# Two-layer modulated mixer with cached attention, rotary positions and RMS norms

A Trainium2 kernel in raw Bass, and a series of changes to it. Each change is traced through the code, then its result is given.

The kernel runs two layers over 1152 token columns, held as eight 128-partition tiles in `xy` and worked in three chunks of 384 columns. Each layer walks `STEPS` of input products, with attention units and transposes placed between them, and then 24 `OUT_STEPS` that add the gated products to the residual. Every input and output product splits weights and activations into high and low parts and accumulates three matmuls for each `k` in PSUM. SyncE loads weights and modulation rows, ScalarE makes high halves and squares, GpSimd makes low halves and bias tables, and VectorE does the arithmetic, including `rsqrt` by three Newton rounds. Within a block, order between engines, and between dependent VectorE instructions, comes from explicit semaphores counted by increments and `wait_ge`.

## The inputs

The reference program's inputs, by name, type and shape:

~~~text
x_prompt: float32 [1, 128, 1024]
x_sample: float32 [1, 1024, 1024]
cache_c_k: float32 [1, 2, 128, 2, 64]
cache_c_v: float32 [1, 2, 128, 2, 64]
cache_d_k: float32 [1, 2, 128, 4, 64]
cache_d_v: float32 [1, 2, 128, 4, 64]
c: float32 [1, 1024]
c_ctx: float32 [1024]
norm_g: float32 [2, 1024]
w_mod: float32 [2, 1024, 3072]
b_mod: float32 [2, 3072]
w_in: float32 [2, 1024, 3584]
w_out: float32 [2, 1024, 1024]
w_s: float32 [2, 4, 128, 128]
b_s: float32 [2, 4, 128]
w_conv: float32 [2, 3, 256]
sink: float32 [2, 4]
rpb: float32 [2, 4, 15, 31]
final_g: float32 [1024]
~~~

## The kernel

This version passes the check below. Parts that the changes do not touch are left out, as marked.

~~~python
from collections import namedtuple
from contextlib import ExitStack
import numpy as np
import concourse.bass as bass
from concourse import mybir
F32 = mybir.dt.float32
F32R = mybir.dt.float32r
I32 = mybir.dt.int32
ALU = mybir.AluOpType
ACT = mybir.ActivationFunctionType
AX_X = mybir.AxisListType.X
P = 128
D_MODEL = 1024
DEPTH = 2
SEQ = 128
DEC_SEQ = 1024
T = DEC_SEQ + SEQ
KT = D_MODEL // P
CH = 384
NCH = T // CH
TT = T // P
LT = DEC_SEQ // P
GRID_W = 64
ROWS = DEC_SEQ // GRID_W
WIN_R = 8
WIN_C = 16
HEAD_DIM = 64
EPS = 1e-6
NEG = -1e30
SCALE = HEAD_DIM ** -0.5
ROPE_BASE = 10000.0
TILES = [("ck", 0), ("cv", 0), ("cq", 0), ("cz", 0), ("cq", 1), ("cz", 1),
# ... lines 33 to 36 left out
N_IN = len(TILES)
NO = {x: n for n, x in enumerate(TILES)}
N_TILES = N_IN + KT
STEPS = [(n, c) for c in range(NCH) for n in range(2)] + [(n, c) for n in range(2, N_IN) for c in range(NCH)]
OUT_STEPS = [(f, c) for f in range(KT) for c in range(2)] + [(f, 2) for f in range(KT)]
OUT_0 = len(STEPS)
N_W = N_IN + 2 * KT
COLUMNS = {"au": 0, "av": 256, "az": 512, "bb": 768, "bc": 1024, "bh": 1280, "bz": 1536, "cq": 1792,
           "ck": 2048, "cv": 2176, "cz": 2304, "dq": 2560, "dk": 2816, "dv": 3072, "dz": 3328}
C_HEADS = (0, 2, 1, 3)
COPIED = ("av", "bc", "cq", "ck", "cv", "dv", "dk", "dq")
RSQRT_MAGIC = 0x5F3759DF
QR, QC = 8, 16
KR, KC = QR + WIN_R // 2, 2 * WIN_C
BLK_R = P // KC
N_CG = GRID_W // QC
N_BLK = ROWS // BLK_R
BIAS_CLASS = (0, 1, 1, 2)
N_CLASS = 3
TABLES = 4
S_W = P + KR * KC
PROBS = 4
assert S_W == 512
def d_keys(i):
    rg, cg = divmod(i, N_CG)
    return (0, ROWS - KR)[rg], min(max(cg * QC - WIN_C // 2, 0), GRID_W - KC)
GROUPS = (("C", 0), ("C", 1), ("D", 0), ("D", 1))
UNITS = [(mixer, i, t, r) for mixer, t in GROUPS for i in range(LT + 1) for r in range(2)]
NU = len(UNITS)
GROUP_U = 2 * (LT + 1)
GROUP_P = LT + 1
def bias_table(u):
    _, i, t, r = UNITS[u]
    rg, cg = divmod(i, N_CG)
    return (((t * 2 + rg) * N_CLASS + BIAS_CLASS[cg]) * 2) + r
N_TABLES = 4 * 2 * N_CLASS
READERS = [[u for u in range(NU) if UNITS[u][0] == "D" and UNITS[u][1] < LT and bias_table(u) == m]
           for m in range(N_TABLES)]
def build(nc, xT, cond, w_mod, b_mod, norm_g, final_g, w_tiles, w_sT, b_s, w_conv, sink, rpb,
          cckT, ccv, cdkT, cdv, ident_c, rope_c, band_c, row_c, col_c, yT, sckT, scvT, sdkT, sdvT):
    with ExitStack() as ctx:
        def sb(name, shape, dt=F32):
            return ctx.enter_context(nc.sbuf_tensor(name, shape, dt))
        def sem(name):
            return ctx.enter_context(nc.semaphore(name))
        x_kept = nc.dram_tensor("x_kept", [P, KT, T], F32, kind="Internal").ap()
# ... lines 83 to 107 left out
        psum = ctx.enter_context(nc.psum_tensor("psum", [P, 8, 512], F32))
        qC, kC, qD, kD = (lambda t: slots[:, t]), slots[:, 2], (lambda t: slots[:, 4 + t]), (lambda t: slots[:, 6 + t])
        vC = slots[:, 3].rearrange("p (t d) -> p t d", t=TT)
        vA = slots[:, 8:10].rearrange("p a n -> p (a n)").rearrange("p (t d) -> p t d", t=TT)
        def vD(t):
            at = slots[:, 0:2] if t else slots[:, 8:10]
            return at.rearrange("p a n -> p (a n)").rearrange("p (b d) -> p b d", d=P)
        V_CTX, V_CACHE = N_CG * N_BLK, N_CG * N_BLK + 1
        flat_prob = prob[:, :, :].rearrange("p a n -> p (a n)")
        flat_table = table[:, :, :].rearrange("p a n -> p (a n)")
        flat_raw = w_raw[:, 1].rearrange("p k n -> p (k n)")
        squares = flat_prob[:, 0:T]
        band = flat_raw[:, 0:4 * P]
        bs = flat_raw[:, 0:2 * P].rearrange("p (j n) -> p j n", j=2)
        wsT = flat_raw[:, 4 * P:8 * P].rearrange("p (h n) -> p h n", h=4)
        cos_t = flat_table[:, 0:DEC_SEQ]
        sin_t = flat_table[:, DEC_SEQ:2 * DEC_SEQ]
        swapped = slots[:, 9, 0:DEC_SEQ]
        x_new = slots[:, 0:2]
        BANK_A = 6
        LAT, CTX = slice(0, DEC_SEQ), slice(DEC_SEQ, T)
        def chunks(ap):
            return ap.rearrange("p (c n) -> p c n", c=NCH)
        diag = slots[:, 8].rearrange("p (t n) -> p t n", t=TT)
        RSTD_BANK = 3
        rstd_all = slots[:, 2]
        def norm_sums(tiles):
            for t in tiles:
                last = nc.tensor.matmul(psum[:, BANK_A, t:t + 1], squares[:, t * P:(t + 1) * P], ones[:, 0:1],
                                        start=True, stop=True)
            return last
        def norm_spread(pe, signals):
            diag_ready, rstd_ready = signals
            for t in range(TT):
                pe.wait_ge(diag_ready, t + 1)
                nc.tensor.matmul(psum[:, RSTD_BANK + t // 3, (t % 3) * P:(t % 3 + 1) * P], ones[:, :], diag[:, t],
                                 start=True, stop=True).then_inc(rstd_ready, 1)
        def rsqrt(own, settle, out, v, s0, s1):
            own(nc.vector.tensor_scalar(s0.bitcast(I32), v.bitcast(I32), 1, None, ALU.arith_shift_right))
            settle()
            own(nc.vector.tensor_scalar(out.bitcast(I32), s0.bitcast(I32), -1, RSQRT_MAGIC, ALU.mult, ALU.add))
            settle()
            for _ in range(3):
                own(nc.vector.scalar_tensor_tensor(s0, out, -0.5, out, ALU.mult, ALU.mult))
                settle()
                own(nc.vector.tensor_tensor(s1, s0, v, ALU.mult))
                settle()
                own(nc.vector.scalar_tensor_tensor(out, s1, 1.5, out, ALU.add, ALU.mult))
                settle()
        def norm_rsqrt(own, settle, lo, hi):
            ms, rstd = small[:, 0, lo:hi], small[:, 1, lo:hi]
            own(nc.vector.tensor_scalar(ms, psum[:, BANK_A, lo:hi], 1.0 / D_MODEL, EPS, ALU.mult, ALU.add))
            settle()
            rsqrt(own, settle, rstd, ms, small[:, 2, lo:hi], small[:, 3, lo:hi])
        def norm_dve(dve, own, settle, signals):
            diag_ready, _ = signals
            norm_rsqrt(own, settle, 0, TT)
            for t in range(TT):
                nc.vector.tensor_scalar(diag[:, t], ident[:, :], small[:, 1, t:t + 1], None, ALU.mult
                                        ).then_inc(diag_ready, 1)
        consts_in = sem("consts_in")
# ... lines 169 to 198 left out
        RAW = (w_raw[:, 0], w_raw[:, 1], flat_table[:, 0:D_MODEL].rearrange("p (k n) -> p k n", k=KT),
               flat_table[:, D_MODEL:2 * D_MODEL].rearrange("p (k n) -> p k n", k=KT))
        def raw_at(w):
            return (1 if w == 1 else 0) if w < N_IN else (w - N_IN) % 4
        def loads_until(layer, w):
            return sum(raw_at(v) == raw_at(w) for v in [*range(N_W)] * layer + [*range(w + 1)])
        def halves_until(layer, w):
            return 2 * (N_W * layer + w)
        def w_halves(w):
            return ((0, 4), (4, 8)) if w < N_IN else ((4, 8), (0, 4))
        def load_weights(sp, layer, w):
            s = signals[layer]
            loaded = (s.w_loaded0, s.w_loaded1, s.w_loaded2, s.w_loaded3)[raw_at(w)]
            sp.dma_start(RAW[raw_at(w)], w_tiles[layer, w if w < N_TILES else w - KT]).then_inc(loaded, 16)
        def high_half(act, layer, w):
            s = signals[layer]
            loaded = (s.w_loaded0, s.w_loaded1, s.w_loaded2, s.w_loaded3)[raw_at(w)]
            act.wait_ge(loaded, 16 * loads_until(layer, w))
            for a, b in w_halves(w):
                nc.scalar.copy(w_hi[:, w % 2, a:b], RAW[raw_at(w)][:, a:b]).then_inc(s.hi_ready, 1)
        def low_half(pool, layer, w):
            s = signals[layer]
            for i, (a, b) in enumerate(w_halves(w)):
                pool.wait_ge(s.hi_ready, halves_until(layer, w) + i + 1)
                nc.gpsimd.tensor_tensor(w_lo[:, w % 2, a:b], RAW[raw_at(w)][:, a:b], w_hi[:, w % 2, a:b],
                                        ALU.subtract).then_inc(s.lo_ready, 1)
        stage = slots[:, :, :].rearrange("p a n -> p (a n)")
        MOD_W = 2 * D_MODEL
# ... lines 227 to 234 left out
        CONSTS = 7
        with nc.Block() as block:
            @block.sync
            def _(sp):
# ... lines 239 to 245 left out
                for k in range(KT):
                    sp.dma_start(xy[:, k], xT[k]).then_inc(x_in, 16)
                for n in range(KT):
                    if n >= 3:
# ... lines 250 to 256 left out
            def _(act):
                act.wait_ge(consts_in, 16 * CONSTS)
                nc.scalar.activation(tanh_c, cond_sb, ACT.Tanh, scale=0.5).then_inc(cond_tanh, 1)
                act.wait_ge(x_in, 16 * KT)
                nc.scalar.activation(squares, xy[:, 0], ACT.Square).then_inc(x_squared, 1)
                for k in range(1, KT):
                    if k > 2:
                        act.wait_ge(squares_added, k - 2)
                    nc.scalar.activation(square_of(k), xy[:, k], ACT.Square).then_inc(x_squared, 1)
                high_half(act, 0, 0)
                high_half(act, 0, 1)
            @block.gpsimd
            def _(pool):
                low_half(pool, 0, 0)
                low_half(pool, 0, 1)
            @block.tensor
            def _(pe):
                pe.wait_ge(cond_ready, 1)
                for k in range(KT):
# ... lines 276 to 282 left out
                    if k == 3:
                        pe.wait_ge(pro_ones, 1)
                        pe.wait_ge(squares_added, KT - 1)
                        norm_sums(range(TT)).then_inc(pro_sums, 1)
                    if k == 5:
                        norm_spread(pe, pro_norm)
# ... lines 289 to 294 left out
            def _(dve):
                step = [0]
                def own(ins):
                    ins.then_inc(pro_step, 1)
                    step[0] += 1
                def settle():
                    dve.wait_ge(pro_step, step[0])
                own(nc.vector.memset(silu_c, 0.0))
                nc.vector.memset(ones[:, :], 1.0).then_inc(pro_ones, 1)
                dve.wait_ge(cond_tanh, 1)
                settle()
                own(nc.vector.scalar_tensor_tensor(tanh_c, tanh_c, 1.0, cond_sb, ALU.add, ALU.mult))
                settle()
                nc.vector.tensor_scalar(silu_c[:, :, 0:2], tanh_c, 0.5, None, ALU.mult).then_inc(cond_ready, 1)
                nc.vector.tensor_scalar(silu[:, :, :], tanh_c, 0.5, None, ALU.mult).then_inc(gate_start, 1)
                for k in range(1, KT):
                    dve.wait_ge(x_squared, k + 1)
                    if k > 1:
                        dve.wait_ge(squares_added, k - 1)
                    nc.vector.tensor_tensor(squares, squares, square_of(k), ALU.add).then_inc(squares_added, 1)
                dve.wait_ge(pro_sums, 1)
                norm_dve(dve, own, settle, pro_norm)
# ... lines 317 to 331 left out
        PARTS = ((LAT, 0), (CTX, 1))
        def pieces(c):
            if c < NCH - 1:
                return [(slice(c * CH, (c + 1) * CH), 0)]
            return [(slice(c * CH, DEC_SEQ), 0), (CTX, 1)]
        def cols_of(c):
            return slice(c * CH, (c + 1) * CH)
        def c_keys(i):
            return [(i + d, at) for d, at in ((-1, 0), (0, P), (1, 3 * P)) if 0 <= i + d < LT]
        def base(u):
            return P if (UNITS[u][0] == "C" and UNITS[u][1] == 0) else 0
        def grid(ap):
            return ap[:, LAT].rearrange("p (r c) -> p r c", c=GRID_W)
        def queries(u):
            mixer, i, t, r = UNITS[u]
            half = slice(64 * r, 64 * r + 64)
            return (qC if mixer == "C" else qD)(t)[half, i * P:(i + 1) * P]
# ... lines 349 to 360 left out
        def unit_width(u):
            return sum(w for _, _, w in score_pieces(u))
# ... lines 363 to 376 left out
        BLOCKS = [len(unit_values(u)) for u in range(NU)]
        BANK_S, BANK_T, BANK_O = 3, 5, 7
        MISC = slice(P, 4 * P)
        LAYER_IN = 5
        LAST = DEPTH - 1
# ... lines 382 to 384 left out
        MOD_AT = [8, 10, 11, 13, 14, 16, 17, 18] + [23, 24, 25, 26, 28, 29, 30, 31] + [37, 38, 39, 40, 41, 42, 44, 45]
        SUM_AT = {20: (0, 0), 22: (0, 1), 33: (1, 0), 35: (1, 1), 52: (2, 0), 54: (2, 1)}
        TURN_MOD_AT = {21: (0, 0), 23: (0, 1), 34: (1, 0), 36: (1, 1), 53: (2, 0), 55: (2, 1)}
        def mod_at(layer, g):
            if g not in (MOD_AT[KT:2 * KT] if layer == LAST else MOD_AT):
                return None
            return 3 * KT + MOD_AT.index(g) - KT if layer == LAST else MOD_AT.index(g)
        def of_third(layer, g, table):
            if g not in table or (layer == LAST and table[g][0] != 1):
                return None
            return (3 if layer == LAST else table[g][0]), table[g][1]
        def sum_at(layer, g):
            return of_third(layer, g, SUM_AT)
        def turn_mod_at(layer, g):
            return of_third(layer, g, TURN_MOD_AT)
        S_AT = {12 + p: p for p in range(18)} | {31 + p: 18 + p for p in range(9)} | {43 + p: 27 + p for p in range(9)}
        T_AT = {s + 2: p for s, p in S_AT.items()}
        V_AT = {s + 3: p for s, p in S_AT.items()}
        S_STEP = {p: s for s, p in S_AT.items()}
        CV_AT = {7 + q: q for q in range(3)}
        DV_AT = {25 + j: (0, j) for j in range(6)} | {37 + j: (1, j) for j in range(6)}
        AV_AT = {46 + q: q for q in range(6)}
        MIX_AT = {56 + q: q for q in range(6)}
        ROPE_AT = {6: 0, 9: 1, 15: 2}
        ROPED = (slots[:, 2, LAT], slots[:, 0, LAT], slots[:, 1, LAT])
        ROPE_TILE = (NO["ck", 0], NO["cq", 0], NO["cq", 1])
# ... lines 411 to 416 left out
        def v_group(t, q):
            return slots[:, dv_pair[t][q // 2], (q % 2) * 512:(q % 2) * 512 + 512]
        def v_source(t, n):
            if n == V_CTX:
                return slots[:, dv_pair[t][0], CTX]
            return v_group(t, n // N_BLK)[:, (n % N_BLK) * P:(n % N_BLK + 1) * P]
        V_GROUPS = [range(3 * j, min(3 * j + 3, V_CTX + 1)) for j in range(6)]
        Y_ORDER = [4, 5, 6, 7, 2, 3, 0, 1]
        DONE = {at: g + 1 for g, at in enumerate(STEPS)}
        N_STEPS = OUT_0 + len(OUT_STEPS)
        ENDS = ([DONE[n, NCH - 1] - 1 for n in range(N_IN)] + [OUT_0 + 2 * f + 1 for f in range(KT)]
                + [OUT_0 + 2 * KT + f for f in range(KT)])
        HIGH_AT = {w: ENDS[w - 2] for w in range(2, N_W)}
        OUT_W = [N_IN + f + (KT if c == 2 else 0) for f, c in OUT_STEPS]
        N_SPLIT = 2 * KT
        MAKE_AT = {17: (0, 3), 18: (3, 6), 19: (6, 9), 20: (9, 12), 21: (12, 15), 22: (15, 16)}
        SPREAD = (5, 7, 6)
        SCALED = ((3, 4, 6), (5, 7))
        def rstd_at(layer, c):
            return rstd_all[:, cols_of(c)] if layer == 0 else psum[:, SPREAD[c], 0:CH]
        def scaled_at(layer, c, k):
            if layer == 0:
                return slots[:, 3 + k, cols_of(c)]
            banks = SCALED[c == 2]
            return psum[:, banks[(KT * c + k) % len(banks)], 0:CH]
        def part_of(c, cols):
            return slice(cols.start - c * CH, cols.stop - c * CH)
        def squares_in(st):
            return sum(f > 0 for f, _ in OUT_STEPS[:st + 1])
        def square_at(f, c):
            return slots[:, 9 + f % 2, cols_of(c)]
        def read_count(n):
            return 1 if n == 0 else n
        def part_read(s, eng, n, c=NCH - 1):
            eng.wait_ge((s.free0, s.free1, s.free2)[c], read_count(n))
        def sync_layer(sp, layer):
            s = signals[layer]
            def load_mod(g):
                j, k = divmod(g, KT)
                if g >= 2:
                    sp.wait_ge(s.mod_used, g - 1)
                rows = (w_mod[layer, k * P:(k + 1) * P, MOD_W:] if j % 3 == 0
                        else w_mod[1, k * P:(k + 1) * P, (j - 1) * D_MODEL:j * D_MODEL])
                sp.dma_start(mod_rows[g % 2], rows).then_inc((s.mod_in0, s.mod_in1)[g % 2], 16)
            def load_table(m):
                if m >= TABLES:
                    sp.wait_ge(s.biased, READERS[m - TABLES][-1] + 1)
                sp.dma_start(table[:, m % TABLES, P:S_W], rpb[layer, m]
                             ).then_inc((s.bias_in0, s.bias_in1, s.bias_in2, s.bias_in3)[m % TABLES], 16)
            def load_vectors(to):
                sp.dma_start(conv_w[:, :, :], w_conv[to]).then_inc(signals[to].layer_in, 16)
                sp.dma_start(sinks[:, :], sink[to]).then_inc(signals[to].layer_in, 16)
                sp.dma_start(ck_c[:, :], cckT[to]).then_inc(signals[to].layer_in, 16)
                sp.dma_start(cv_c[:, :], ccv[to]).then_inc(signals[to].layer_in, 16)
                sp.dma_start(ck_d[:, :, :], cdkT[to]).then_inc(signals[to].layer_in, 16)
            def load_rope(to):
                sp.dma_start(flat_table[:, 0:2 * DEC_SEQ], rope_c).then_inc(signals[to].rope_in, 16)
            def load_x(f, part):
                cols = slice(0, 2 * CH) if part == 0 else cols_of(2)
                src = xT[f, :, cols] if layer == 0 else x_kept[:, f, cols]
                sp.dma_start(x_new[:, f % 2, cols], src).then_inc(
                    (s.x_loaded0, s.x_loaded1, s.x_loaded2, s.x_loaded3)[2 * part + f % 2], 16)
            def load_ring(g):
                for w in range(N_IN + 4, N_W):
                    if HIGH_AT[w - 4] == g:
                        sp.wait_ge(s.lo_ready, halves_until(layer, w - 3))
                        load_weights(sp, layer, w)
# ... lines 484 to 492 left out
            for g in range(OUT_0):
# ... lines 494 to 498 left out
                if g == 5:
                    sp.wait_ge(s.chunk_done, 5)
                    sp.dma_start(vD(0)[:, V_CACHE], cdv[layer, :, 0, :]).then_inc(s.cache0_in, 16)
                    if layer > 0:
                        sp.wait_ge(signals[layer - 1].x_saved, 16 * 2 * KT)
                    for at in range(2):
                        load_mod(3 * KT * layer + at)
# ... lines 506 to 516 left out
                        load_table(m)
                if g == 70:
                    sp.wait_ge(s.mix_read, 6)
                    load_weights(sp, layer, N_IN + 1)
                    sp.wait_ge(s.biased, NU)
                    load_weights(sp, layer, N_IN + 2)
                    load_weights(sp, layer, N_IN + 3)
                if g == 76:
                    sp.wait_ge(s.values_ready, NU // 2)
                    for f in range(2):
                        load_x(f, 0)
                        load_x(f, 1)
                at = mod_at(layer, g - 1)
                if at is not None and at + 2 < 3 * KT + KT * layer:
                    load_mod(at + 2)
            for st, (f, c) in enumerate(OUT_STEPS):
                g = OUT_0 + st
                load_ring(g)
                if layer < LAST and st == 2:
                    sp.wait_ge(s.bc_used, 2)
                    load_vectors(layer + 1)
                if layer < LAST and st in (19, 20):
                    sp.wait_ge(s.lo_ready, halves_until(layer, N_W - 3 + st - 19))
                    load_weights(sp, layer + 1, st - 19)
                if layer < LAST and st == 22:
                    sp.wait_ge(s.lo_ready, halves_until(layer, N_W))
                    load_rope(layer + 1)
                if c > 0:
                    sp.wait_ge(s.x_chunk, st + 1)
                    if f + 2 < KT:
                        load_x(f + 2, c - 1)
                    if layer < LAST:
                        cols = slice(0, 2 * CH) if c == 1 else cols_of(2)
                        sp.dma_start(x_kept[:, f, cols], xy[:, f, cols]).then_inc(s.x_saved, 16)
        def pool_layer(pool, layer, step):
            s = signals[layer]
            def own(ins):
                ins.then_inc(s.pool_step, 1)
                step[0] += 1
            def settle():
                pool.wait_ge(s.pool_step, step[0])
            def make_table(m):
                tab = table[:, m % TABLES, P:S_W].rearrange("p (r c) -> p r c", c=KC)
                rg, cls = m // (2 * N_CLASS) % 2, m // 2 % N_CLASS
                rows = row_mask[:, rg, :].rearrange("p (r o) -> p r o", o=1).broadcast_to([P, KR, KC])
                cols = col_mask[:, cls:cls + 1, :].broadcast_to([P, KR, KC])
                pool.wait_ge((s.bias_in0, s.bias_in1, s.bias_in2, s.bias_in3)[m % TABLES], 16 * (m // TABLES + 1 + N_TABLES // TABLES * layer))
                own(nc.gpsimd.tensor_tensor(tab, rows, tab, ALU.subtract))
                settle()
                nc.gpsimd.tensor_tensor(tab, tab, cols, ALU.add).then_inc(s.bias_ready, 1)
            table_at = {m: S_STEP[READERS[m - TABLES][-1] // 2] for m in range(TABLES, N_TABLES)}
            for g in range(N_STEPS):
# ... lines 569 to 571 left out
                if g in ROPE_AT:
                    j = ROPE_AT[g]
                    pool.wait_ge(s.swap_ready, j + 1)
                    if j == 0:
                        pool.wait_ge(s.rope_in, 16 * (layer + 1))
                    nc.gpsimd.tensor_tensor(ROPED[j], ROPED[j], cos_t, ALU.mult).then_inc(s.cos_ready, 1)
                if g == 19:
                    pool.wait_ge(s.rope_ready, 3)
                    nc.gpsimd.memset(table[:, :, 0:P], 0.0).then_inc(s.zeros_put, 1)
                    for m in range(TABLES):
                        make_table(m)
                for m, at in table_at.items():
                    if at == g:
                        make_table(m)
                if layer < LAST and g >= N_STEPS - 2:
                    low_half(pool, layer + 1, g - (N_STEPS - 2))
        def scalar_layer(act, layer):
            s = signals[layer]
            def make_high(to, c, k):
                act.wait_ge(signals[to].scaled, KT * c + k + 1)
                for cols, cnd in pieces(c):
                    last = nc.scalar.activation(h_hi[:, k, cols], scaled_at(to, c, k)[:, part_of(c, cols)], ACT.Identity,
                                                bias=mods[:, to, k, cnd:cnd + 1])
                last.then_inc(signals[to].h_hi_ready, 1)
            def copy_part(n, c):
# ... lines 597 to 641 left out
                if part == "dq":
# ... lines 643 to 654 left out
                    return
                nc.scalar.mul(dst[:, cols], psum[:, bank, 0:CH], scale).then_inc(signal, 1)
                if c == NCH - 1 and part in ("ck", "cv", "dk"):
                    if n == 1:
# ... lines 659 to 661 left out
                    out = {"ck": sckT[layer], "cv": scvT[layer], "dk": sdkT[layer, t]}[part]
                    act.dma_start(out, dst[:, CTX]).then_inc(s.k_out if part == "dk" else s.c_out, 16)
            def tanh_part(n, c):
                part, t = TILES[n]
# ... lines 666 to 691 left out
            def copy_probs(u):
                n = BLOCKS[u]
                act.wait_ge(s.turned, u + 1)
                if u >= 2:
                    act.wait_ge(s.values_ready, u // 2)
                nc.scalar.copy(probT[:, u % 2, 0:n * P], psum[:, BANK_T + u % 2, 0:n * P]).then_inc(s.copied, 1)
# ... lines 698 to 725 left out
            def y_high(c):
                act.wait_ge(s.chunk_done, OUT_0 - 3 + c + 1)
                for k in Y_ORDER:
                    if k >= 4:
# ... lines 730 to 732 left out
                    else:
                        part_read(s, act, NO["au", k], c)
                    nc.scalar.copy(h_hi[:, k, cols_of(c)], xy[:, k, cols_of(c)]).then_inc(s.y_hi_ready, 1)
            if layer == 0:
                for c in range(NCH):
                    nc.scalar.copy(rstd_all[:, cols_of(c)], psum[:, RSTD_BANK + c, 0:CH]).then_inc(pro_copied, 1)
                for c in range(NCH):
                    for k in range(KT):
# ... lines 741 to 744 left out
            for g, (n, c) in enumerate(STEPS):
# ... lines 746 to 760 left out
                natural(g + 1)
                if g >= OUT_0 - 3:
                    y_high(g - (OUT_0 - 3))
            for st, (f, c) in enumerate(OUT_STEPS):
                g = OUT_0 + st
                for w in range(2, N_W):
                    if HIGH_AT[w] == g:
                        act.wait_ge(s.chunk_done, g + 1)
                        high_half(act, layer, w)
                if layer < LAST and st == len(OUT_STEPS) - 2:
                    act.wait_ge(s.chunk_done, g + 1)
                    high_half(act, layer + 1, 0)
                if st == 2:
                    part_read(s, act, NO["bz", 1])
                if f >= 3:
                    act.wait_ge(s.sq_added, squares_in(st) - (4 if c < 2 else 2))
                act.wait_ge(s.x_chunk, st + 1)
                dst = squares[:, cols_of(c)] if f == 0 else square_at(f, c)
                nc.scalar.activation(dst, xy[:, f, cols_of(c)], ACT.Square).then_inc(s.x_sq, 1)
                if layer < LAST:
                    if st == len(OUT_STEPS) - 1:
                        high_half(act, layer + 1, 1)
                    for at in range(*MAKE_AT[st]) if st in MAKE_AT else ():
                        make_high(layer + 1, at // KT, at % KT)
                if layer == LAST:
                    for at in range(*MAKE_AT[st - 1]) if st - 1 in MAKE_AT else ():
                        act.wait_ge(y_scaled, at + 1)
                        act.dma_start(yT[at % KT, :, cols_of(at // KT)], slots[:, 3 + at % KT, cols_of(at // KT)]
                                      ).then_inc(y_out, 16)
        def tensor_layer(pe, layer):
            s = signals[layer]
            def products(w, k, cols, bank, order):
                for a, h in ((w_hi, h_hi), (w_hi, h_lo), (w_lo, h_hi)):
                    last = nc.tensor.matmul(psum[:, bank, 0:CH], a[:, w % 2, k, :], h[:, k, cols],
                                            start=(k == order[0] and a is w_hi and h is h_hi),
                                            stop=(k == order[-1] and a is w_lo))
                return last
# ... lines 798 to 828 left out
            def turn_rows(sources, signal):
                for b, src in enumerate(sources):
                    last = nc.tensor.transpose(psum[:, BANK_O, (b + 1) * P:(b + 2) * P], src, ident[:, :])
                last.then_inc(signal, 1)
# ... lines 833 to 842 left out
            def mod_sums(j, c):
                for q in range(4):
                    last = nc.tensor.matmul(psum[32 * q:32 * q + 32, BANK_O, P:P + 256], ones[:, 0:32],
                                            mod_part[c][:, q * 256:(q + 1) * 256],
                                            start=True, stop=True, skip_group_check=True)
                last.then_inc(s.mod_sum, 1)
            def mod_turn(j, c):
                for f in range(2):
                    last = nc.tensor.transpose(psum[:, BANK_O, (f + 1) * P:(f + 2) * P],
                                               mod_row[f], ident[:, :])
                last.then_inc(s.mod_turned, 1)
# ... lines 854 to 872 left out
            def misc(g):
                if g not in misc_at:
                    return
                at = misc_at.index(g)
                if at:
                    misc_free(misc_at[at - 1])
                before = sum(v < g for v in V_AT)
                if before:
                    pe.wait_ge(s.gated, before)
                if g in CV_AT:
                    q = CV_AT[g]
                    pe.wait_ge(s.cv_in, NCH)
                    turn_rows([slots[:, 10, t * P:(t + 1) * P] for t in range(3 * q, 3 * q + 3)], s.cv_turned)
                if g in sums_here:
                    j, c = sums_here[g]
                    pe.wait_ge(s.mod_used, KT * (j + 1))
                    mod_sums(j, c)
                if g in turns_here:
                    mod_turn(*turns_here[g])
                if g in DV_AT:
                    t, j = DV_AT[g]
                    if j == 0:
                        for b in range(NCH):
                            part_read(s, pe, NO["dv", t], b)
                    turn_rows([v_source(t, b) for b in V_GROUPS[j]], s.dv_turned)
                if g in AV_AT:
                    q = AV_AT[g]
                    part_read(s, pe, NO["av", q // 3], q % 3)
                    src = slots[:, raw_slot["av", q // 3]]
                    turn_rows([src[:, t * P:(t + 1) * P] for t in range(3 * (q % 3), 3 * (q % 3) + 3)], s.av_turned)
                if g in MIX_AT:
                    q = MIX_AT[g]
                    if q == 0:
                        pe.wait_ge(s.av_normal, 1)
                        pe.wait_ge(s.mix_in, 16 * (layer + 1))
                    mix(q)
            def sum_tokens(at, lo, hi, adds):
                pe.wait_ge(at.sq_added, adds)
                norm_sums(range(lo, hi)).then_inc(at.sums_ready, 1)
            def sum_last(at):
                pe.wait_ge(at.sq_added, squares_in(len(OUT_STEPS) - 2))
                pe.wait_ge(at.x_sq, len(OUT_STEPS))
                for t in range(6, TT):
                    tokens = slice(t * P, (t + 1) * P)
                    nc.tensor.matmul(psum[:, BANK_A, t:t + 1], squares[:, tokens], ones[:, 0:1], start=True, stop=False)
                    last = nc.tensor.matmul(psum[:, BANK_A, t:t + 1], slots[:, 9 + (KT - 1) % 2, tokens], ones[:, 0:1],
                                            start=False, stop=True)
                last.then_inc(at.sums_ready, 1)
            def spread_tokens(at, lo, hi):
                for t in range(lo, hi):
                    pe.wait_ge(at.diag_ready, t + 1)
                    nc.tensor.matmul(psum[:, SPREAD[t // 3], (t % 3) * P:(t % 3 + 1) * P], ones[:, :],
                                     diag_of(t), start=True, stop=True).then_inc(at.rstd_ready, 1)
            order = range(KT)
            for g, (n, c) in enumerate(STEPS):
                if n == 0 and layer > 0:
                    pe.wait_ge(signals[layer - 1].x_chunk, len(OUT_STEPS) - 2 + c)
                if n == 1 and c == 0 and layer == 0:
                    pe.wait_ge(pro_copied, NCH)
                if n == 1 and layer > 0:
                    pe.wait_ge(s.h_lo_ready, KT * (3 if c == 2 else 2))
                if n >= 2:
                    pe.wait_ge((s.free0, s.free1, s.free2)[c], n - 1)
                for at, k in enumerate(order):
                    if at == 4:
                        misc(g)
                        if layer > 0 and g == 0:
                            pe.wait_ge(s.h_lo_ready, KT * 2)
                            sum_last(signals[layer - 1])
                    if at == 5 and layer > 0 and g == 1:
                        spread_tokens(signals[layer - 1], 6, TT)
                    if c == 0 and at % 4 == 0:
                        pe.wait_ge(s.lo_ready, halves_until(layer, n) + at // 4 + 1)
                    if n == 0:
                        pe.wait_ge(s.h_lo_ready, KT * c + k + 1)
                    last = products(n, k, cols_of(c), (3 if n == 1 else 0) + c, order)
                last.then_inc(s.chunk_done, 1)
                if g in T_AT:
# ... lines 951 to 981 left out
            for st, (f, c) in enumerate(OUT_STEPS):
# ... lines 983 to 987 left out
                for at, k in enumerate(order):
                    if at == 4:
                        if st == 16:
                            sum_tokens(s, 0, 6, squares_in(15))
                    if at == 7 and st == 17:
                        spread_tokens(s, 0, 6)
                    if at % 4 == 0:
                        pe.wait_ge(s.lo_ready, halves_until(layer, w) + at // 4 + 1)
                    if f == 0:
                        pe.wait_ge(s.y_lo_ready, KT * c + at + 1)
                    last = products(w, k, cols_of(c), st % 3, order)
                last.then_inc(s.chunk_done, 1)
            if layer == LAST:
                sum_last(s)
                spread_tokens(s, 6, TT)
        def vector_layer(dve, layer, told, pending):
            s = signals[layer]
            def tell(ins, signal=s.dve_step):
                ins.then_inc(signal, 1)
                told[signal.name] = told.get(signal.name, 0) + 1
                pending[signal.name] = (signal, told[signal.name])
            def settle():
                for signal, count in pending.values():
                    dve.wait_ge(signal, count)
                pending.clear()
            def make_scaled(to, c, k):
                banks = len(SCALED[c == 2])
                if to > 0 and KT * c + k >= banks:
                    dve.wait_ge(signals[to].h_lo_ready, KT * c + k - banks + 1)
                for cols, cnd in pieces(c):
                    at = part_of(c, cols)
# ... lines 1019 to 1029 left out
            def make_rstd(at, lo, hi):
                dve.wait_ge(at.sums_ready, 1 if lo == 0 else 2)
                norm_rsqrt(tell, settle, lo, hi)
                for t in range(lo, hi):
                    nc.vector.tensor_scalar(diag_of(t), ident[:, :], small[:, 1, t:t + 1], None, ALU.mult
                                            ).then_inc(at.diag_ready, 1)
            def y_of(part, t):
                return xy[:, 2 * "abcd".index(part[0]) + t]
# ... lines 1038 to 1086 left out
            def take_part(n, c):
# ... lines 1088 to 1094 left out
                if part[1] == "z":
                    if n_tanh[0] == 0 and layer > 0:
                        dve.wait_ge(signals[layer - 1].x_saved, 16 * 2 * KT)
                    dve.wait_ge(s.tanh_ready, n_tanh[0] + 1)
                    n_tanh[0] += 1
# ... lines 1100 to 1196 left out
            def norm_unit(u):
# ... lines 1198 to 1201 left out
                row = prob[:, u % PROBS, 0:width]
                nc.vector.tensor_scalar(row, row, stat[:, u % 4, 2:3], None, ALU.mult).then_inc(s.normed, 1)
            def gate_pair(pair):
                mixer, i, t, _ = UNITS[2 * pair]
# ... lines 1206 to 1231 left out
            else:
                before = signals[layer - 1]
                make_rstd(before, 6, TT)
                dve.wait_ge(before.rstd_ready, TT)
                for k in range(KT):
                    make_scaled(layer, 2, k)
# ... lines 1238 to 1241 left out
            for g, (n, c) in enumerate(STEPS):
# ... lines 1243 to 1265 left out
                if g + 1 in MIX_AT:
                    read_mix(MIX_AT[g + 1])
                if g >= OUT_0 - 3:
                    y_low(g - (OUT_0 - 3))
            def add_squares(st):
                f, c = OUT_STEPS[st]
                if f == 0:
                    return
                cols = cols_of(c)
                dve.wait_ge(s.x_sq, st + 1)
                dve.wait_ge(s.sq_added, squares_in(st) - 1)
                nc.vector.tensor_tensor(squares[:, cols], squares[:, cols], square_at(f, c), ALU.add
                                        ).then_inc(s.sq_added, 1)
            for st, (f, c) in enumerate(OUT_STEPS):
                g = OUT_0 + st
                if c < 2:
                    dve.wait_ge((s.x_loaded0, s.x_loaded1)[f % 2], 16 * (f // 2 + 1 + KT // 2 * layer))
                else:
                    dve.wait_ge((s.x_loaded2, s.x_loaded3)[f % 2], 16 * (f // 2 + 1 + KT // 2 * layer))
                dve.wait_ge(s.chunk_done, g + 1)
                settle()
                for cols, cnd in pieces(c):
                    at = slice(cols.start - c * CH, cols.stop - c * CH)
                    last = nc.vector.scalar_tensor_tensor(xy[:, f, cols], psum[:, st % 3, at],
                                                          mods[:, layer, 2 * KT + f, cnd:cnd + 1], x_new[:, f % 2, cols],
                                                          ALU.mult, ALU.add)
                tell(last, s.x_chunk)
                if st not in (0, 16):
                    add_squares(st - 1)
                if st == 15:
                    add_squares(st)
                    make_rstd(s, 0, 6)
                if st in MAKE_AT:
                    settle()
                    for at in range(*MAKE_AT[st]):
                        tc, tk = divmod(at, KT)
                        if layer < LAST:
                            if tk == 0:
                                dve.wait_ge(s.rstd_ready, 3 * (tc + 1))
                            make_scaled(layer + 1, tc, tk)
# ... lines 1306 to 1313 left out
            if layer == LAST:
                make_rstd(s, 6, TT)
                dve.wait_ge(s.rstd_ready, TT)
                for k in range(KT):
                    make_out(2, k)
        def make_out(c, k):
            nc.vector.scalar_tensor_tensor(slots[:, 3 + k, cols_of(c)], xy[:, k, cols_of(c)], fin_g[:, k:k + 1],
                                           psum[:, SPREAD[c], 0:CH], ALU.mult, ALU.mult).then_inc(y_scaled, 1)
        def diag_of(t):
            at = T + (t if t < 6 else t - 6) * P
            return flat_prob[:, at:at + P]
        y_scaled = sem("y_scaled")
        y_out = sem("y_out")
        with nc.Block() as block:
            @block.sync
            def _(sp):
                for layer in range(DEPTH):
                    sync_layer(sp, layer)
                for k in range(KT):
                    sp.wait_ge(y_scaled, N_SPLIT + k + 1)
                    sp.dma_start(yT[k, :, cols_of(2)], slots[:, 3 + k, cols_of(2)]).then_inc(y_out, 16)
                for out in (signals[LAST].c_out, signals[LAST].v_out, signals[LAST].k_out):
                    sp.wait_ge(out, 32 * DEPTH)
                sp.wait_ge(y_out, 16 * 3 * KT)
            @block.gpsimd
            def _(pool):
                step = [0]
                for layer in range(DEPTH):
                    pool_layer(pool, layer, step)
            @block.scalar
            def _(act):
                for layer in range(DEPTH):
                    scalar_layer(act, layer)
            @block.tensor
            def _(pe):
                for layer in range(DEPTH):
                    tensor_layer(pe, layer)
            @block.vector
            def _(dve):
                told, pending = {}, {}
                for layer in range(DEPTH):
                    vector_layer(dve, layer, told, pending)
# ... lines 1356 to 1396 left out
def kernel(x_prompt, x_sample, cache_c_k, cache_c_v, cache_d_k, cache_d_v, c, c_ctx, norm_g, w_mod, b_mod,
# ... lines 1398 to 1405 left out
    def heads_c(m, axis):
        parts = np.split(m, 4, axis=axis)
        return cat([parts[h] for h in C_HEADS], axis=axis)
    def columns(part, t):
        m = a["w_in"][:, :, COLUMNS[part]:COLUMNS[part] + (P if part in ("ck", "cv") else 2 * P)]
        if part in ("cq", "cz"):
            m = heads_c(m, 2)
        return m[:, :, t * P:(t + 1) * P]
# ... lines 1414 to 1441 left out
    args = {k: nc.dram_tensor("in_" + k, v.shape, F32, kind="ExternalInput").ap() for k, v in data.items()}
    args |= {k: nc.dram_tensor("out_" + k, s, F32, kind="ExternalOutput").ap() for k, s in outs.items()}
# ... lines 1444 to 1450 left out
~~~

## The check

Each version is built for the chip and then run in the instruction-level simulator with its race detector on. The run must end, and the outputs must be finite and agree with the reference within bounds. A version can fail by a data race (a PSUM bank conflict among them), a semaphore race, a deadlock, NaN or inf, wrong values, a read of memory that it has not written, or a refusal by the build. The simulator fills memory that was never written with NaN and refuses most reads of bytes that still belong to an earlier tile.

## Change 1, to the kernel above

~~~diff
--- before.py
+++ after.py
@@ -117,6 +117,7 @@
         flat_table = table[:, :, :].rearrange("p a n -> p (a n)")
         flat_raw = w_raw[:, 1].rearrange("p k n -> p (k n)")
         squares = flat_prob[:, 0:T]
+        square = slots[:, 10]
         band = flat_raw[:, 0:4 * P]
         bs = flat_raw[:, 0:2 * P].rearrange("p (j n) -> p j n", j=2)
         wsT = flat_raw[:, 4 * P:8 * P].rearrange("p (h n) -> p h n", h=4)
@@ -148,11 +149,13 @@
             own(nc.vector.tensor_scalar(out.bitcast(I32), s0.bitcast(I32), -1, RSQRT_MAGIC, ALU.mult, ALU.add))
             settle()
             for _ in range(3):
-                own(nc.vector.scalar_tensor_tensor(s0, out, -0.5, out, ALU.mult, ALU.mult))
+                own(nc.vector.tensor_tensor(s0, out, out, ALU.mult))
                 settle()
                 own(nc.vector.tensor_tensor(s1, s0, v, ALU.mult))
                 settle()
-                own(nc.vector.scalar_tensor_tensor(out, s1, 1.5, out, ALU.add, ALU.mult))
+                own(nc.vector.tensor_scalar(s0, s1, -0.5, 1.5, ALU.mult, ALU.add))
+                settle()
+                own(nc.vector.tensor_tensor(out, out, s0, ALU.mult))
                 settle()
         def norm_rsqrt(own, settle, lo, hi):
             ms, rstd = small[:, 0, lo:hi], small[:, 1, lo:hi]
@@ -443,8 +446,6 @@
             return slice(cols.start - c * CH, cols.stop - c * CH)
         def squares_in(st):
             return sum(f > 0 for f, _ in OUT_STEPS[:st + 1])
-        def square_at(f, c):
-            return slots[:, 9 + f % 2, cols_of(c)]
         def read_count(n):
             return 1 if n == 0 else n
         def part_read(s, eng, n, c=NCH - 1):
@@ -583,6 +584,12 @@
                 for m, at in table_at.items():
                     if at == g:
                         make_table(m)
+                if 17 < g - OUT_0 < len(OUT_STEPS):
+                    st = g - OUT_0 - 1
+                    pool.wait_ge(s.x_sq, st + 1)
+                    pool.wait_ge(s.sq_added, squares_in(st) - 1)
+                    nc.gpsimd.tensor_tensor(squares[:, cols_of(2)], squares[:, cols_of(2)], square[:, cols_of(2)],
+                                            ALU.add).then_inc(s.sq_added, 1)
                 if layer < LAST and g >= N_STEPS - 2:
                     low_half(pool, layer + 1, g - (N_STEPS - 2))
         def scalar_layer(act, layer):
@@ -772,11 +779,11 @@
                     high_half(act, layer + 1, 0)
                 if st == 2:
                     part_read(s, act, NO["bz", 1])
-                if f >= 3:
-                    act.wait_ge(s.sq_added, squares_in(st) - (4 if c < 2 else 2))
+                if f >= 2:
+                    act.wait_ge(s.sq_added, squares_in(st) - (2 if c < 2 else 1))
                 act.wait_ge(s.x_chunk, st + 1)
-                dst = squares[:, cols_of(c)] if f == 0 else square_at(f, c)
-                nc.scalar.activation(dst, xy[:, f, cols_of(c)], ACT.Square).then_inc(s.x_sq, 1)
+                dst = squares if f == 0 else square
+                nc.scalar.activation(dst[:, cols_of(c)], xy[:, f, cols_of(c)], ACT.Square).then_inc(s.x_sq, 1)
                 if layer < LAST:
                     if st == len(OUT_STEPS) - 1:
                         high_half(act, layer + 1, 1)
@@ -909,15 +916,6 @@
             def sum_tokens(at, lo, hi, adds):
                 pe.wait_ge(at.sq_added, adds)
                 norm_sums(range(lo, hi)).then_inc(at.sums_ready, 1)
-            def sum_last(at):
-                pe.wait_ge(at.sq_added, squares_in(len(OUT_STEPS) - 2))
-                pe.wait_ge(at.x_sq, len(OUT_STEPS))
-                for t in range(6, TT):
-                    tokens = slice(t * P, (t + 1) * P)
-                    nc.tensor.matmul(psum[:, BANK_A, t:t + 1], squares[:, tokens], ones[:, 0:1], start=True, stop=False)
-                    last = nc.tensor.matmul(psum[:, BANK_A, t:t + 1], slots[:, 9 + (KT - 1) % 2, tokens], ones[:, 0:1],
-                                            start=False, stop=True)
-                last.then_inc(at.sums_ready, 1)
             def spread_tokens(at, lo, hi):
                 for t in range(lo, hi):
                     pe.wait_ge(at.diag_ready, t + 1)
@@ -938,7 +936,7 @@
                         misc(g)
                         if layer > 0 and g == 0:
                             pe.wait_ge(s.h_lo_ready, KT * 2)
-                            sum_last(signals[layer - 1])
+                            sum_tokens(signals[layer - 1], 6, TT, squares_in(len(OUT_STEPS) - 1))
                     if at == 5 and layer > 0 and g == 1:
                         spread_tokens(signals[layer - 1], 6, TT)
                     if c == 0 and at % 4 == 0:
@@ -998,7 +996,7 @@
                     last = products(w, k, cols_of(c), st % 3, order)
                 last.then_inc(s.chunk_done, 1)
             if layer == LAST:
-                sum_last(s)
+                sum_tokens(s, 6, TT, squares_in(len(OUT_STEPS) - 1))
                 spread_tokens(s, 6, TT)
         def vector_layer(dve, layer, told, pending):
             s = signals[layer]
@@ -1274,7 +1272,7 @@
                 cols = cols_of(c)
                 dve.wait_ge(s.x_sq, st + 1)
                 dve.wait_ge(s.sq_added, squares_in(st) - 1)
-                nc.vector.tensor_tensor(squares[:, cols], squares[:, cols], square_at(f, c), ALU.add
+                nc.vector.tensor_tensor(squares[:, cols], squares[:, cols], square[:, cols], ALU.add
                                         ).then_inc(s.sq_added, 1)
             for st, (f, c) in enumerate(OUT_STEPS):
                 g = OUT_0 + st
@@ -1290,10 +1288,11 @@
                                                           mods[:, layer, 2 * KT + f, cnd:cnd + 1], x_new[:, f % 2, cols],
                                                           ALU.mult, ALU.add)
                 tell(last, s.x_chunk)
-                if st not in (0, 16):
+                if 0 < st < 16:
                     add_squares(st - 1)
+                if st == 15 or st == len(OUT_STEPS) - 1:
+                    add_squares(st)
                 if st == 15:
-                    add_squares(st)
                     make_rstd(s, 0, 6)
                 if st in MAKE_AT:
                     settle()
~~~

The change squares into one tile, `square`, moves part of the last third's additions to GpSimd, replaces `sum_last` with `sum_tokens`, and splits the `rsqrt` round into four instructions. Two things are to be checked: whether the waits on `sq_added` keep each column range of `square` until its addition has read it, and whether the GpSimd and VectorE additions into `squares` cover every step once, in order.

For c < 2 a step is `st = 2 * f + c`, and from f == 1 on `squares_in(st)` is `st - 1`. ScalarE's wait at f >= 2 asks for `st - 3` additions, and addition number `st - 3` is that of step `st - 2`, the reader of the same columns of `square`. For c == 2 it asks for `squares_in(st - 1)`, again the previous owner of `cols_of(2)`. At f == 1 each range is first written, in slot 10, where the removed `square_at` also put f == 1. Each range is held until it has been read.

VectorE adds steps 2 to 15, 14 additions. On GpSimd `17 < g - OUT_0 < len(OUT_STEPS)` gives steps 17 to 22, six more, and VectorE adds step 23. The sum of 21 equals `squares_in(23)`, for which `sum_tokens` waits. Every adder first waits for `squares_in(st) - 1`, so both engines add in turn.

In `rsqrt`, `s0` is `out * out`, `s1` is `v * out * out`, and the new `s0` is `1.5 - 0.5 * s1`, with a `settle()` after each instruction. The Newton step is intact.

Verdict: it passes the check.

Result: the version passed the check.

## Change 2, on top of change 1

~~~diff
--- before.py
+++ after.py
@@ -149,7 +149,7 @@
             own(nc.vector.tensor_scalar(out.bitcast(I32), s0.bitcast(I32), -1, RSQRT_MAGIC, ALU.mult, ALU.add))
             settle()
             for _ in range(3):
-                own(nc.vector.tensor_tensor(s0, out, out, ALU.mult))
+                own(nc.vector.scalar_tensor_tensor(s0, out, -0.5, out, ALU.mult, ALU.mult))
                 settle()
                 own(nc.vector.tensor_tensor(s1, s0, v, ALU.mult))
                 settle()
~~~

The change makes the first instruction of each `rsqrt` round a `scalar_tensor_tensor` that multiplies `out` by -0.5 and by `out`. Two things are to be checked: whether `s0` and `s1`, with the later `tensor_scalar`, form the factor 1.5 - 0.5 * v * out * out, and whether the `own` and `settle()` calls order every read of `s0` after its write.

The first instruction now gives `s0` = -0.5 * out * out, and `tensor_tensor(s1, s0, v, ALU.mult)` gives `s1` = -0.5 * v * out * out. The version it starts from applies the half afterwards, in `tensor_scalar(s0, s1, -0.5, 1.5, ALU.mult, ALU.add)`, and that line stays. The constant -0.5 therefore acts twice, and the factor is 1.5 + 0.25 * v * out * out.

With v * out * out equal to 1, where a Newton round must leave `out` alone, the factor is 1.75. The product grows to 3.06, the second factor is 2.27 and the third 5.43. Three rounds leave `out` about 21.5 times too large.

Each of the four instructions goes through `own` and is followed by `settle()`. The first `s0` is complete before `s1` reads it, and the second before `out` does, so no order is lost. The scale error passes through `norm_rsqrt` into the norms of both layers and into `make_out`. The key and value outputs and `yT` all carry wrong values.

Verdict: it gives wrong values.

Result: the version gave wrong values.

~~~text
output 0 (1, 128, 1024): relative error 2.326e+01 (under 2e-2 is asked for); farthest at (0, 17, 478): 713.3571166992188 for 8.759596824645996
output 1 (1, 1024, 1024): relative error 2.324e+01 (under 2e-2 is asked for); farthest at (0, 804, 945): 853.0950317382812 for -3.8751158714294434
output 2 (1, 2, 128, 2, 64): relative error 2.017e+01 (under 2e-2 is asked for); farthest at (0, 1, 109, 1, 9): -282.614501953125 for -5.008294582366943
output 3 (1, 2, 128, 2, 64): relative error 2.002e+01 (under 2e-2 is asked for); farthest at (0, 1, 31, 1, 25): 318.8548889160156 for 6.550771713256836
output 4 (1, 2, 128, 4, 64): relative error 2.001e+01 (under 2e-2 is asked for); farthest at (0, 1, 88, 3, 28): -296.2199401855469 for -10.45964241027832
[cut]
~~~

## Change 3, on top of change 1

~~~diff
--- before.py
+++ after.py
@@ -440,8 +440,7 @@
         def scaled_at(layer, c, k):
             if layer == 0:
                 return slots[:, 3 + k, cols_of(c)]
-            banks = SCALED[c == 2]
-            return psum[:, banks[(KT * c + k) % len(banks)], 0:CH]
+            return psum[:, (5, 7)[k % 2] if c == 2 else 3 + k % 2, 0:CH]
         def part_of(c, cols):
             return slice(cols.start - c * CH, cols.stop - c * CH)
         def squares_in(st):
~~~

The change makes `scaled_at` alternate between PSUM banks 3 and 4 for the first two chunks and 5 and 7 for the last, without consulting `SCALED`. Two things are to be checked: whether banks 3 and 4 hold nothing else still needed when they are written, and whether the `h_lo_ready` count in `make_scaled` matches the distance at which a bank is reused.

Output products use banks `st % 3`, which are 0 to 2, and `SPREAD` puts the first two chunks' rstd in banks 5 and 7. `SCALED` is ((3, 4, 6), (5, 7)), so banks 3 and 4 already took scaled values, and for c == 2 the choice by `k % 2` equals the old one. Nothing else is displaced.

For the first two chunks a bank now returns after two indices, while `make_scaled` still takes `banks = len(SCALED[c == 2])`, which is 3. Index i = KT * c + k therefore waits for `h_lo_ready` of i - 2, which covers index i - 3; covering the bank's previous owner, i - 2, takes a count of i - 1. At index 2 the test `KT * c + k >= banks` is false and no wait on `h_lo_ready` is made at all.

`MAKE_AT[17]` is (0, 3), and the printed `rstd_ready` wait there is only at `tk == 0`. Index 2 then writes bank 3 with no wait on the low half of index 0, which reads that bank. The Trainium skill, in VectorE: DVE Perf Modes, says a next instruction that is not held starts earlier, so even a place in the same queue would be no substitute. This is a data race.

Verdict: it fails with a data race.

Result: the version failed with a data race.

~~~text
RaceCondition: Single-core race (core 0)
WRITE(psum) without proper synchronization with prior op READ(psum) which is DVE instruction #713, but this WRITE is only synchronized with DVE instructions through #711.
Prior Instruction I-12872 : DVE TensorScalarPtr wait:S[h_hi_ready_1]>=1 out=[dt.float32r@h_lo_set:[[9216, 128], [1, 384]]] in=[dt.float32@psum_set+1536:[[4096, 128], [1, 384]], dt.float32@mods_set+48:[[96, 128], [1, 1]], dt.float32r@h_hi_set:[[9216, 128], [1, 384]]] op0=AluOpType.add reverse0=False op1=AluOpType.subtract reverse1=False apply_transpose=False is_tensor_scalar_addr=False is_scalar_tensor_tensor=True is_tensor_tensor_scan=False negate_second_output=False  update:S[h_lo_ready_1]++1
[cut]
~~~

## Change 4, on top of change 1

~~~diff
--- before.py
+++ after.py
@@ -524,12 +524,14 @@
                     load_weights(sp, layer, N_IN + 3)
                 if g == 76:
                     sp.wait_ge(s.values_ready, NU // 2)
+                    if layer > 0:
+                        sp.wait_ge(signals[layer - 1].x_saved, 16 * 2 * KT)
                     for f in range(2):
                         load_x(f, 0)
                         load_x(f, 1)
-                at = mod_at(layer, g - 1)
-                if at is not None and at + 2 < 3 * KT + KT * layer:
-                    load_mod(at + 2)
+                at = mod_at(layer, g + 1)
+                if at is not None and g + 1 not in MOD_AT[:2]:
+                    load_mod(at)
             for st, (f, c) in enumerate(OUT_STEPS):
                 g = OUT_0 + st
                 load_ring(g)
@@ -542,6 +544,9 @@
                 if layer < LAST and st == 22:
                     sp.wait_ge(s.lo_ready, halves_until(layer, N_W))
                     load_rope(layer + 1)
+                at = mod_at(layer, g + 1)
+                if at is not None:
+                    load_mod(at)
                 if c > 0:
                     sp.wait_ge(s.x_chunk, st + 1)
                     if f + 2 < KT:
~~~

The change issues each `load_mod` one step ahead of the step listed for its index, adds the same call to the output steps, and adds a wait on `x_saved` before `load_x`. Two things are to be checked: whether each index is loaded exactly once in both layers, as `mod_in0` and `mod_in1` counts assume, and whether the `mod_used` and `x_saved` waits can always be satisfied.

At `g == 5` each layer loads `3 * KT * layer + at` for two values: indices 0 and 1 in layer 0, 24 and 25 in layer 1. The new guard skips `MOD_AT[:2]`, which is steps 8 and 10. In layer 0 these are exactly indices 0 and 1, so 2 to 23 are loaded once. In the last layer `mod_at` answers only for the eight steps of `MOD_AT[KT:2 * KT]`, the first 23 and the last 31, giving 24 to 31, and neither 8 nor 10 is among them. Indices 24 and 25 are loaded again at g = 22 and 23.

Index 24 is the thirteenth even index, so one load per index brings `mod_in0` to 208. The load at `g == 5` reaches that and releases the reader of `mod_rows[0]`. The second load waits only for `mod_used` of 23 and writes the same row, raising the count to 224, with nothing ordering it against that read: a data race. The count of 224 would also release index 26 too soon, but index 24 is read earlier.

The waits can all be met. Layer 0 makes 16 saves, 256 on `x_saved`, already awaited at `g == 5`. `MOD_AT` ends at 45, so the output steps load nothing.

Verdict: it fails with a data race.

Result: the version failed with a data race.

~~~text
RaceCondition: Single-core race (core 0)
READ(xy) without proper synchronization with prior op WRITE(xy) that updates mod_in0 to 224, but this READ only waited on mod_in0 >= 208. The prior op is SDMA packets on HWDGE queue of SP (qSPDynamicHW) engines 0,1,2,3,4,5,6,7,8,9,10,11,12,13,14,15 (#183 on engine 0).
Prior Instruction I-577 :  SP DMACopy wait:S[mod_used]>=23 out=[dt.float32@xy_set:[[9216, 128], [1, 1024]]] in=[dt.float32@in_w_mod_set+3147776:[[3072, 128], [1, 1024]]] queue=qSPDynamicHW mode=Copy oob_is_err=True cce_op=AluOpType.bypass single_packet=False ant_dge_precooked=True  update:S[mod_in0]+=16
[cut]
~~~

## Change 5, on top of change 1

~~~diff
--- before.py
+++ after.py
@@ -153,9 +153,7 @@
                 settle()
                 own(nc.vector.tensor_tensor(s1, s0, v, ALU.mult))
                 settle()
-                own(nc.vector.tensor_scalar(s0, s1, -0.5, 1.5, ALU.mult, ALU.add))
-                settle()
-                own(nc.vector.tensor_tensor(out, out, s0, ALU.mult))
+                own(nc.vector.scalar_tensor_tensor(out, s1, 1.5, out, ALU.add, ALU.mult))
                 settle()
         def norm_rsqrt(own, settle, lo, hi):
             ms, rstd = small[:, 0, lo:hi], small[:, 1, lo:hi]
~~~

The change replaces the last two instructions of each `rsqrt` round with one `scalar_tensor_tensor` that adds 1.5 to `s1` and multiplies by `out`. Two things are to be checked: whether `out` may be both an input and the output of that instruction, and whether `s1` then holds the term that must be added to 1.5 for a Newton step.

The new line is `scalar_tensor_tensor(out, s1, 1.5, out, ALU.add, ALU.mult)`, with the same access pattern for `out` as input and as output. Each element is read for its own result and written at its own place, and the removed `tensor_tensor(out, out, s0, ALU.mult)` had the same overlap. `s1` is complete by the `settle()` in front, and the one behind closes the round. The use of `out` in place holds.

In the version it starts from, the round opens with `tensor_tensor(s0, out, out, ALU.mult)`, so `s0` is out * out and `s1` is v * out * out. The -0.5 stood only in the removed `tensor_scalar`. The new line therefore multiplies `out` by 1.5 + v * out * out, where a Newton step needs 1.5 - 0.5 * v * out * out.

With v * out * out equal to 1 the factors of the three rounds are 2.5, 7.75 and about 377, so `rstd` ends near 7300 times too large. It scales the normalised activations in both layers and the rows that `make_out` writes, so every output is wrong.

Verdict: it gives wrong values.

Result: the version gave wrong values.

~~~text
output 0 (1, 128, 1024): relative error 9.402e+03 (under 2e-2 is asked for); farthest at (0, 15, 42): -337219.1875 for 2.836276054382324
output 1 (1, 1024, 1024): relative error 9.330e+03 (under 2e-2 is asked for); farthest at (0, 933, 155): 347219.65625 for -5.758379936218262
output 2 (1, 2, 128, 2, 64): relative error 7.484e+03 (under 2e-2 is asked for); farthest at (0, 1, 104, 1, 5): 114933.375 for 3.5714845657348633
output 3 (1, 2, 128, 2, 64): relative error 7.466e+03 (under 2e-2 is asked for); farthest at (0, 1, 4, 1, 4): 144168.53125 for 6.808465480804443
output 4 (1, 2, 128, 4, 64): relative error 7.410e+03 (under 2e-2 is asked for); farthest at (0, 1, 88, 3, 28): -122939.7890625 for -10.45964241027832
[cut]
~~~
